# A change to a kernel

A Trainium2 kernel in raw Bass. Each change is traced through the code before it is run; then its result is given, and at the end why.

## The inputs

From the reference program:

~~~python
D_MODEL = 1024
BATCH = 1
SEQ = 512
DEPTH = 1
HGRN_KDIM = 128
HGRN_VDIM = 128
HGRN_HEADS = D_MODEL // HGRN_KDIM
HGRN_WIDTH = HGRN_HEADS * HGRN_KDIM
GLA_CHUNK = 64
SG_CHUNK = 128
SG_GROUP_CH = 128
SG_GROUPS = D_MODEL // SG_GROUP_CH
SG_WIDTH = SG_GROUPS * SG_GROUP_CH
IN_SPLITS = (HGRN_WIDTH, HGRN_WIDTH, HGRN_WIDTH, HGRN_WIDTH, HGRN_WIDTH,
             SG_WIDTH, SG_WIDTH, SG_WIDTH, D_MODEL, D_MODEL)
IN_WIDTH = 5 * HGRN_WIDTH + 3 * SG_WIDTH + 2 * D_MODEL
RMS_EPS = 1e-6
LN_EPS = 1e-5
LB_FLOOR = 1e-20
DEPTH_2 = 2
GRID_W = 64
CTX_LEN = 256
N_MIXERS = 2
BLK = 128
WINDOW = 128
ROPE_BASE = 10000.0
EPS = 1e-6
NEG_INF = -1e30
A_HEADS = 16
A_KV_HEADS = 4
A_GROUP = A_HEADS // A_KV_HEADS
A_HEAD_DIM = 64
A_WIDTH = A_HEADS * A_HEAD_DIM
A_KV_WIDTH = A_KV_HEADS * A_HEAD_DIM
A_IN = A_WIDTH + 2 * A_KV_WIDTH + A_WIDTH
B_HEADS = 16
B_NOPE = 64
B_ROPE = 32
B_V = 64
B_Q_RANK = 256
B_KV_RANK = 128
B_WIDTH = B_HEADS * B_V
_drawn_inputs = setup_inputs
def setup_inputs(seed=0):
    out = dict(first_inputs(seed))
    for name, value in second_inputs(seed + 1).items():
        if name != "x":
            out[name + "_2"] = value
    return out
def setup_inputs(seed=0):
    import zlib
    import numpy as np
    out = dict(_drawn_inputs(seed))
    spreads = {}
    factors = {'gnorm_w': 3.68,
     'ln_w': 5.623,
     'ln_b': 8.0,
     'b_s': 3.073,
     'norm_g_0_2': 8.0,
     'ada_b_0_2': 3.962,
     'a_sinks_0_2': 8.0,
     'norm_g_1_2': 8.0,
     'ada_b_1_2': 5.299,
     'b_q_norm_1_2': 8.0,
     'b_kv_norm_1_2': 8.0}
    for name, (base, spread) in spreads.items():
        noise = np.random.default_rng([zlib.crc32(name.encode()), seed]).standard_normal(out[name].shape)
        drawn = base * np.exp(spread * noise) if base else spread * noise
        out[name] = __import__('jax').numpy.asarray(drawn.astype(out[name].dtype))
    for name, factor in factors.items():
        out[name] = (out[name] * factor).astype(out[name].dtype)
    return out
~~~

## The kernel

This version passes the check below. Parts that the changes do not touch are left out, as marked.

~~~python
import concourse.bass as bass
from concourse import mybir
from contextlib import ExitStack
F32 = mybir.dt.float32
F32R = mybir.dt.float32r
U8 = mybir.dt.uint8
ACT = mybir.ActivationFunctionType
ALU = mybir.AluOpType
AX = mybir.AxisListType
P = 128
D = 1024
KT = D // P
S = 512
NT = S // P
C = 256
# ... lines 16 to 18 left out
STRIP = 256
# ... lines 20 to 23 left out
GELU_B = GELU_A * 0.044715
HEAD_STRIPS = ("q", "v", "ff", "ada", "fb", "i", "ga", "ada")
# ... lines 26 to 32 stand in the diff
ALL = C + S
NC = C // P
BLK = 128
NEG_INF = -1e30
EPS = 1e-6
class Phase:
    def __init__(self, before, iters, strips, counted=True):
# ... lines 40 to 42 left out
        self.k0 = before.k0 + before.iters * len(before.split) if before else 0
        self.a0 = before.a0 + before.iters * (len(before.strips) - len(before.split)) if before else 0
# ... lines 45 to 47 left out
        self.last = before.strips[-2:] if before else ()
# ... lines 49 to 61 left out
def block_kernel(nc, t):
    ctx = ExitStack()
    with ctx:
        place = {"at": (nc.sbuf_base + 63) // 64 * 64}
        def at(name, shape, dtype, offset):
            return nc.alloc_sbuf_tensor_at(name, shape, dtype, offset=offset)
        def region(nbytes):
            start = place["at"]
            place["at"] += (nbytes + 31) // 32 * 32
            assert place["at"] <= nc.sbuf_usable_end, place["at"] - nc.sbuf_usable_end
            return start
        KB = 1024
        r_raw, r_w = region(16 * KB), region(32 * KB)
        r_h, r_ya, r_yb = region(32 * KB), region(32 * KB), region(32 * KB)
        raw = at("raw", [P, 2, 2048], F32, r_raw)
# ... lines 77 to 80 left out
        ya_hi = at("ya_hi", [P, KT, S], F32R, r_ya)
        ya_lo = at("ya_lo", [P, KT, S], F32R, r_ya + 16 * KB)
# ... lines 83 to 102 left out
        r_tmp = region(8 * KB)
        r_s = region(20 * KB)
# ... lines 105 to 116 left out
        ident = at("ident", [P, P], F32, region(512))
# ... lines 118 to 120 left out
        yc_hi = at("yc_hi", [P, KT, C], F32R, r_yb + 16 * KB)
        yc_lo = at("yc_lo", [P, KT, C], F32R, r_yb + 24 * KB)
        q_all = at("q_all", [P, KT, ALL], F32, r_ya)
        va = at("va", [P, NC + NT, A_KV * A_HD], F32, r_ya + 24 * KB)
        k_all = at("k_all", [P, A_KV, ALL], F32, r_yb + 16 * KB)
        g_lat = at("g_lat", [P, KT, S], F32, r_vs)
        g_ctx = at("g_ctx", [P, KT, C], F32, r_s)
        c_tok = at("c_tok", [P, NC, D], F32, r_vs)
        xcT = at("xcT", [P, KT, C], F32, r_s + 8 * KB)
# ... lines 130 to 140 stand in the diff
        ckv_lo = at("ckv_lo", [P, ALL], F32R, r_ya + 11 * KB)
        cq = at("cq", [P, 2, S], F32, r_ya + 14 * KB)
# ... lines 143 to 146 left out
        vb = at("vb", [P, NC + NT, D], F32, r_yb)
        probT_b = at("probT_b", [P, 2, ALL], F32, r_yb + 24 * KB)
        q_b = at("q_b", [P, 2, S], F32, r_h + 16 * KB)
        k_b = at("k_b", [P, 2, ALL], F32, r_h + 20 * KB)
        prob_b = at("prob_b", [P, 2, ALL], F32, r_h + 26 * KB)
        o_b = at("o_b", [P, NT, D], F32, r_h)
# ... lines 153 to 181 left out
        cT = at("cT", [P, KT, 2], F32, region(64))
        v_stat = at("v_stat", [P, NT, 2], F32, r_mv)
# ... lines 184 to 190 stand in the diff
        def sem(name):
            return ctx.enter_context(nc.semaphore(name))
# ... lines 193 to 256 left out
        s_nh = sem("s_nh")
        s_nhh = sem("s_nhh")
        s_nhl = sem("s_nhl")
        s_nx = sem("s_nx")
# ... lines 261 to 267 stand in the diff
        s_tr = sem("s_tr")
        s_cpa = sem("s_cpa")
# ... lines 270 to 272 left out
        s_ot = sem("s_ot")
        s_og = sem("s_og")
# ... lines 275 to 285 left out
        IN = {n: i * D for i, n in enumerate(
# ... lines 287 to 299 left out
        a_out = Phase(a_g, 2, ("o", "o"))
        b_in = Phase(a_out, 1, ("cq", "kv"))
        b_g = Phase(b_in, 2, ("g", "g"))
# ... lines 303 to 321 stand in the diff
            return {2: 1, 4: 3, 5: 4, 6: 4}[n]
        def score_parts(keys):
            parts, col = [], 0
            for a, z in keys:
                while a < z:
                    n = min(z - a, S - col % S)
                    parts.append((col, a, n))
                    a, col = a + n, col + n
            return parts
        def k_of(a, slot, n=STRIP):
            return a[:, slot, 0:KT * n].rearrange("p (k n) -> p k n", k=KT)
        @block.sync
        def _(sp):
            sp.dma_start(x_tok[:, :, :], t["x"][0, :, :].rearrange("(n p) d -> p n d", p=P)).then_inc(s_x, 16)
# ... lines 336 to 342 left out
            def load(ph, it, s, src):
                n = ph.n(it, s)
                if s >= 2 or ph.last or not (isinstance(it, int) and it == 0):
                    kinds = (tuple(ph.strips[s - 2:s]) if s >= 2 else
                             tuple(ph.strips[-2:] if not (isinstance(it, int) and it == 0) else ph.last)[s:] + tuple(ph.strips[:s]))
                    splits = sum(k != "ada" for k in kinds)
                    if kinds[0] == "ada":
                        sp.wait_ge(s_ada, ph.a(it, s) - (2 - splits) + 1)
                    else:
                        sp.wait_ge(s_lo, ph.k(it, s) - splits + 1)
                for dst, part in src:
                    sp.dma_start(dst, part).then_inc(s_raw[s % 2], 16 * (2 // len(src)))
# ... lines 355 to 399 left out
            sp.wait_ge(s_ml, KT)
            sp.dma_start(c_tok[:, :, :], t["ctx_2"][0, :, :].rearrange("(n p) d -> p n d", p=P)).then_inc(s_in2, 16)
            sp.wait_ge(s_xt, 2 * KT)
            sp.dma_start(cos_a[:, :], t["cos_a"]).then_inc(s_taba, 16)
            sp.dma_start(sin_a[:, :], t["sin_a"]).then_inc(s_taba, 16)
            sp.dma_start(sink8[:, :], t["a_sinks_0_2"].partition_broadcast(P)).then_inc(s_taba, 16)
            def cols_of(w, c, n=STRIP):
                return w.rearrange("(k p) n -> p k n", p=P)[:, :, c:c + n]
            def plain(ph, w, c0):
                for it in range(ph.iters):
                    for s in range(2):
                        load(ph, it, s, [(k_of(raw, s % 2), cols_of(w, c0 + (2 * it + s) * STRIP))])
            plain(a_q, t["a_w_in_0_2"], 0)
            plain(a_kv, t["a_w_in_0_2"], A_HEADS * A_HD)
# ... lines 414 to 420 stand in the diff
            sp.wait_ge(s_free, b_in.t0)
            sp.dma_start(cos_b[0:B_QK, :], t["cos_b"]).then_inc(s_tabb, 16)
            sp.dma_start(sin_b[0:B_QK, :], t["sin_b"]).then_inc(s_tabb, 16)
# ... lines 424 to 432 left out
            for n in range(NT):
                sp.wait_ge(s_fe, 2 * n + 2)
# ... lines 435 to 437 left out
        def _(act):
# ... lines 439 to 589 left out
            def pair(k):
                return tmp[:, 2 * (k % 2):2 * (k % 2) + 2, :].rearrange("p a s -> p (a s)")
# ... lines 592 to 634 left out
            for n, (ph, it, s) in enumerate(seq):
# ... lines 636 to 639 left out
                if ph is a_kv and s == 0:
                    for j in range(2):
                        act.wait_ge(s_kk, j + 1)
                        for hh in range(2):
                            for d in range(2):
                                last = nc.scalar.activation(k_all[d * A_HD:(d + 1) * A_HD, 2 * j + hh, :],
                                                            pair(j)[hh * A_HD:(hh + 1) * A_HD, 0:ALL], ACT.Copy)
                        last.then_inc(s_kd, 1)
# ... lines 648 to 657 stand in the diff
            def turned(u, x, n, pT):
                act.wait_ge(s_tr, u + 1)
                if not (isinstance(u, int) and u < 2):
# ... lines 661 to 681 stand in the diff
                nc.scalar.activation(a, b, ACT.Copy)
                nc.scalar.activation(c, d, ACT.Copy).then_inc(s_nhh, 1)
# ... lines 684 to 688 left out
            act.wait_ge(s_nhl, 3 * KT)
            norm([[x1T[:, k, :]] for k in range(KT)], [None] * KT, S)
            parts([(h_hi[:, k, :], tmp[:, k % 2, :]) for k in range(KT)])
            act.wait_ge(s_nhl, 4 * KT)
# ... lines 693 to 702 left out
            act.wait_ge(s_nhl, 5 * KT + 3)
# ... lines 704 to 711 left out
            hi(b_v, 0, 1, (s_proj, b_v.t0))
# ... lines 713 to 721 stand in the diff
                    h, i = units[x]
                    exps(u, x, prob_b, ps[:, 2 * (x % 2):2 * (x % 2) + 2, :].rearrange("p a s -> p (a s)")[:, 0:ALL],
# ... lines 724 to 729 left out
            for k in range(KT):
                cnt["h"] += 1
                act.wait_ge(s_nh, cnt["h"])
                nc.scalar.activation(ya_hi[:, k, :], pair(k)[:, 0:S], ACT.Copy).then_inc(s_nhh, 1)
# ... lines 734 to 743 left out
        def _(pool):
# ... lines 745 to 793 left out
            def low(parts):
                cnt["h"] += 1
                pool.wait_ge(s_nhh, cnt["h"])
                for dst, src, high in parts:
                    last = nc.gpsimd.tensor_tensor(dst, src, high.bitcast(F32), ALU.subtract)
                last.then_inc(s_nhl, 1)
            def pair(k):
                return tmp[:, 2 * (k % 2):2 * (k % 2) + 2, :].rearrange("p a s -> p (a s)")
# ... lines 802 to 812 left out
            lo(a_q, 1, 0)
# ... lines 814 to 821 stand in the diff
            lo(b_in, 0, 1)
# ... lines 823 to 841 left out
        def _(dve):
            v = nc.vector
            chain = {"n": 0}
            def link(ins):
                chain["n"] = chain["n"] + 1
                ins.then_inc(s_dve, 1)
                dve.wait_ge(s_dve, chain["n"])
# ... lines 849 to 1062 left out
            def pair(k):
                return tmp[:, 2 * (k % 2):2 * (k % 2) + 2, :].rearrange("p a s -> p (a s)")
# ... lines 1065 to 1122 left out
            for j in range(2):
# ... lines 1124 to 1129 left out
                dve.sem_inc(s_free, 1)
            for j in range(2):
                dve.wait_ge(s_proj, a_kv.t(0, 1) + j + 1)
                dst = va[:, NC:NC + NT, :] if j == 0 else va[:, 0:NC, :]
                src = ps[:, 2 * j:2 * j + (2, 1)[j], :].rearrange("p a s -> p (a s)").rearrange("p (n c) -> p n c", c=STRIP)
                v.tensor_copy(dst, src).then_inc(s_free, 1)
            dve.wait_ge(s_kd, 2)
            for it in range(a_g.iters):
                for s in range(2):
                    for j in range(2):
                        m = 4 * it + 2 * s + j
# ... lines 1141 to 1172 stand in the diff
                dve.wait_ge(s_own, own["n"])
            own = {"n": 0}
            def turned(u, x, n, pT):
                dve.wait_ge(s_tr, u + 1)
                if not (isinstance(u, int) and u < 2):
# ... lines 1178 to 1241 stand in the diff
                v.scalar_tensor_tensor(x1T[:, k, :], ps[:, 2 * j, :], ada_a[:, 2, k, 0:1], x1T[:, k, :], ALU.mult, ALU.add)
                v.scalar_tensor_tensor(xcT[:, k, :], ps[:, 2 * j + 1, 0:C], ada_a[:, 2, k, 1:2], xcT[:, k, :],
                                       ALU.mult, ALU.add).then_inc(s_free, 1)
# ... lines 1245 to 1299 left out
                    last = v.tensor_copy(k_b[0:B_NOPE, b, 0:C], ps[0:B_NOPE, 7, 0:C])
                last.then_inc(s_upe, 1)
# ... lines 1302 to 1310 stand in the diff
                    link_s(v.reduce_max(a_small[:, x % 2, 0:1], src, AX.X))
                    v.tensor_scalar(a_small[:, x % 2, 1:2], a_small[:, x % 2, 0:1], -float(B_QK) ** -0.5, None,
                                    ALU.mult).then_inc(s_neg, 1)
                if 1 <= x <= len(units):
                    turned(u - 1, x - 1, NC + NT, probT_b)
                if x >= 2:
# ... lines 1317 to 1330 stand in the diff
                                       ALU.mult, ALU.add).then_inc(s_free, 1)
# ... lines 1332 to 1336 left out
        def _(pe):
            mm = nc.tensor.matmul
# ... lines 1339 to 1341 left out
            nc.tensor.transpose(ps[:, 3, 0:VROWS], vec_rows[0:VROWS, :], ident[0:VROWS, 0:VROWS]).then_inc(s_vt, 1)
# ... lines 1343 to 1577 left out
            def scores(u, parts):
                if not (isinstance(u, int) and u < 2):
                    pe.wait_ge(s_exp, u - 1)
                for col, q, k in parts:
                    n = k.shape[-1]
                    b = 2 * par(u) + col // S
                    last = mm(ps[:, b, col % S:col % S + n], q, k, start=True, stop=True)
                last.then_inc(s_sc, 1)
            par_of = [0]
            def par(u):
                return par_of[0] % 2
            def turn(u, p, n, prob):
                pe.wait_ge(s_exp, u + 1)
                if not (isinstance(u, int) and u < 1):
                    pe.wait_ge(s_cpa, u)
                    pe.wait_ge(s_cpd, u)
                a = in_banks(n)
                for b in range(n):
                    o = ps[:, 4, b * P:(b + 1) * P] if b < a else ps[:, 5, (b - a) * P:(b - a + 1) * P]
                    last = nc.tensor.transpose(o, prob[:, p, b * P:(b + 1) * P], ident[:, :])
                last.then_inc(s_tr, 1)
            def weigh(u, p, blocks, pT, val):
                pe.wait_ge(s_cpa, u + 1)
                pe.wait_ge(s_cpd, u + 1)
                if not (isinstance(u, int) and u < 1):
                    pe.wait_ge(s_oo, u)
# ... lines 1604 to 1641 stand in the diff
                    if k >= 2:
                        pe.wait_ge(s_og, c0 + k - 1)
                    for i in range(tiles):
                        lat = i >= tiles - NT
                        n = i - (tiles - NT) if lat else i
# ... lines 1647 to 1660 stand in the diff
            norm(KT, [C])
            project(b_in, 0, 0, 1, False)
            pe.wait_ge(s_nhl, 5 * KT)
# ... lines 1664 to 1717 left out
            for x in range(len(units) + 2):
                if x < len(units):
                    h, i = units[x]
# ... lines 1721 to 1739 stand in the diff
                for s in range(2):
# ... lines 1741 to 1761 left out
    row, col = np.arange(S) // 64, np.arange(S) % 64
# ... lines 1763 to 1773 left out
    mask_a = np.zeros((P, C + 3 * BLK), np.float32)
# ... lines 1775 to 1794 left out
~~~

## The check

Each version is built for the chip and then run in the instruction-level simulator with its race detector on. The run must end, and the outputs must be finite and agree with the reference within bounds. A version can fail by a data race, a semaphore race, a deadlock, NaN or inf, wrong values, a read of memory that it has not written, or a refusal by the build. The simulator fills memory that was never written with NaN and refuses most reads of bytes that still belong to an earlier tile.

## Change 1, to the kernel above

~~~diff
--- before.py
+++ after.py
@@ -26,7 +26,6 @@
 GATE_STRIPS = ("u|gb", "ada", "u|gb", "ada")
 MERGE_STRIPS = ("ma", "pa", "ada", "mb", "pb", "ada")
 OUT_STRIPS = ("o", "o")
-BUSY = (5, 3)
 A_HEADS, A_KV, A_HD, A_GROUP = 16, 4, 64, 4
 B_HEADS, B_NOPE, B_ROPE, B_V, B_QR, B_KVR = 16, 64, 32, 64, 256, 128
 B_QK = B_NOPE + B_ROPE
@@ -130,11 +129,30 @@
         cos_a = at("cos_a", [P, S], F32, r_s + 16 * KB)
         sin_a = at("sin_a", [P, S], F32, r_s + 18 * KB)
         mask_a = at("mask_a", [P, C + 3 * BLK], F32, r_s + 16 * KB)
-        o_tok = at("o_tok", [P, NC + NT, D], F32, r_h)
-        q_st = at("q_st", [P, 2, ALL], F32, r_h + 24 * KB)
-        k_st = at("k_st", [P, ALL], F32, r_yb)
-        prob_a = at("prob_a", [P, 2, ALL], F32, r_yb + 3 * KB)
-        probT_a = at("probT_a", [P, 2, ALL], F32, r_yb + 9 * KB)
+        q_sk = [at(f"q_sk{n}", [P, A_GROUP, ALL], F32R, r_h + 12 * KB * n) for n in range(2)]
+        kh_sk = [at(f"kh_sk{n}", [P, ALL], F32R, r_yb + 6 * KB * n) for n in range(2)]
+        kl_sk = [at(f"kl_sk{n}", [P, ALL], F32R, r_yb + 6 * KB * n + 3 * KB) for n in range(2)]
+        PROB = C + 3 * BLK
+        prob = [at(f"prob{n}", [P, PROB], F32, b + 4 * PROB * i) for n, (b, i) in enumerate(
+            [(r_h + 24 * KB, 0), (r_h + 24 * KB, 1), (r_h + 24 * KB, 2), (r_w + 8 * KB, 0), (r_w + 8 * KB, 1),
+             (r_w + 8 * KB, 2), (r_w + 24 * KB, 0), (r_w + 24 * KB, 1)])]
+        v_sk = [at(f"v_sk{n}", [P, A_KV, 2 * A_HD], F32R, b) for n, b in enumerate(
+            [r_yb + 12 * KB, r_yb + 14 * KB, r_yb + 28 * KB, r_yb + 30 * KB, r_w + 29 * KB, r_ya + 30 * KB])]
+        pT_hi = [at(f"pT_hi{n}", [P, S], F32R, r_tmp + 4 * KB * n) for n in range(2)]
+        pT_lo = [at(f"pT_lo{n}", [P, S], F32R, r_tmp + 4 * KB * n + 2 * KB) for n in range(2)]
+        o_low = [at(f"o_low{n}", [P, S], F32, r_ya + 24 * KB + 2 * KB * n) for n in range(2)]
+        A_QUADS = A_KV * (NC + NT)
+        m_neg = at("m_neg", [P, 4 * A_QUADS], F32, r_s + 16 * KB + 4 * PROB)
+        p_sum = at("p_sum", [P, 4 * A_QUADS], F32, r_s + 16 * KB + 4 * PROB + 384)
+        m_raw = at("m_raw", [P, 4 * A_QUADS], F32, r_s + 16 * KB + 4 * PROB + 768)
+        r_inv = at("r_inv", [P, 4 * A_QUADS], F32, r_s + 16 * KB + 4 * PROB + 1152)
+        r_two = at("r_two", [P, NC + NT, 2 * A_HEADS], F32R, r_w + 31 * KB)
+        sink_neg = at("sink_neg", [P, A_HEADS], F32, r_w + 31 * KB + 768)
+        sel = at("sel", [P, A_HEADS, A_HD], F32R, r_yb)
+        sel_one = at("sel_one", [P, A_HEADS], F32, r_yb + 4 * KB)
+        r_row = at("r_row", [P, ALL], F32R, r_yb + 6 * KB)
+        ga_hi = at("ga_hi", [P, KT, S], F32R, r_h)
+        ga_lo = at("ga_lo", [P, KT, S], F32R, r_h + 16 * KB)
         cq_hi = at("cq_hi", [P, 2, S], F32R, r_ya)
         cq_lo = at("cq_lo", [P, 2, S], F32R, r_ya + 4 * KB)
         ckv_hi = at("ckv_hi", [P, ALL], F32R, r_ya + 8 * KB)
@@ -184,7 +202,6 @@
         v_rstd = at("v_rstd", [P, NT], F32, r_mv + 32)
         v_bn = at("v_bn", [P, 2, 6], F32, r_mv + 64)
         sink8 = at("sink8", [P, A_HEADS], F32, region(64))
-        sink_st = at("sink_st", [P, 2 * A_GROUP], F32, region(32))
         mods = at("mods", [P, 2, KT], F32, region(64))
         a_small = at("a_small", [P, 2, 8], F32, region(64))
         ps = ctx.enter_context(nc.psum_tensor("ps", [P, 8, S], F32))
@@ -261,7 +278,27 @@
         s_sig2 = sem("s_sig2")
         s_kk = sem("s_kk")
         s_kd = sem("s_kd")
-        s_stage = sem("s_stage")
+        s_akh = sem("s_akh")
+        s_akl = sem("s_akl")
+        s_aqh = sem("s_aqh")
+        s_aql = sem("s_aql")
+        s_aqd = sem("s_aqd")
+        s_avh = sem("s_avh")
+        s_avl = sem("s_avl")
+        s_asc = sem("s_asc")
+        s_amax = sem("s_amax")
+        s_aneg = sem("s_aneg")
+        s_aexp = sem("s_aexp")
+        s_atr = sem("s_atr")
+        s_aph = sem("s_aph")
+        s_apl = sem("s_apl")
+        s_apv = sem("s_apv")
+        s_alow = sem("s_alow")
+        s_aout = sem("s_aout")
+        s_ayg = sem("s_ayg")
+        s_asink = sem("s_asink")
+        s_ainv = sem("s_ainv")
+        s_arow = sem("s_arow")
         s_sc = sem("s_sc")
         s_neg = sem("s_neg")
         s_exp = sem("s_exp")
@@ -303,19 +340,19 @@
         b_v = Phase(b_g, 1, ("v", "v"), counted=False)
         b_up = Phase(b_v, B_HEADS // 4, ("up", "up"), counted=False)
         b_out = Phase(b_up, 2, ("o", "o"))
-        A_UNITS = A_GROUP * (NC + NT)
-        B_UNITS = NT
-        def a_unit(i):
-            if i < NC:
-                return [(0, C)], [(0, C)]
-            lo, hi = max(i - 1, NC), min(i + 2, NC + NT)
-            keys = [(0, C), (lo * P, hi * P)]
-            m0 = C if i > NC else C + BLK
-            return keys, [(0, C), (m0, m0 + (hi - lo) * P)]
-        A_TILES = [(i, h) for i in range(NC + NT) for h in range(A_GROUP)]
-        def a_step(g, x):
-            gx, y = (g, x) if x >= 0 else (g - 1, x + A_UNITS)
-            return A_UNITS * g + x, gx, y, A_TILES[y][0], A_TILES[y][1]
+        def quad_blocks(i):
+            return list(range(NC)) + (list(range(max(i - 1, NC), min(i + 2, NC + NT))) if i >= NC else [])
+        QUADS = [(g, i) for g in range(A_KV) for i in range(NC + NT)]
+        BLOCKS = [[(g, b) for b in quad_blocks(i)] for g, i in QUADS]
+        FIRST = [sum(len(b) for b in BLOCKS[:x]) for x in range(A_QUADS + 1)]
+        def key_parts(k, i):
+            n, lo = P * len(quad_blocks(i)), max(i - 1, NC) * P
+            if i < NC or lo == C:
+                parts = [(c, k[:, c:min(c + S, n)]) for c in range(0, n, S)]
+            else:
+                both = bass.AP(tensor=k[:, :].tensor, offset=k[:, :].offset, ap=[k[:, :].ap[0], [lo, 2], [1, C]])
+                parts = [(0, both)] + ([(S, k[:, lo + C:lo + n - C])] if n > S else [])
+            return parts
         def blocks_of(keys):
             return [b for a, z in keys for b in range(a // P, z // P)]
         def in_banks(n):
@@ -414,7 +451,17 @@
             plain(a_g, t["a_w_in_0_2"], A_HEADS * A_HD + 2 * A_KV * A_HD)
             sp.wait_ge(s_free, a_g.t0)
             sp.dma_start(mask_a[:, :], t["mask_a"]).then_inc(s_mska, 16)
-            plain(a_out, t["a_w_o_0_2"], 0)
+            def out_strip(n):
+                load(a_out, n // 2, n % 2, [(k_of(raw, n % 2), cols_of(t["a_w_o_0_2"], n * STRIP))])
+            for n in range(3):
+                out_strip(n)
+            for g in range(1, A_KV):
+                for half in range(2):
+                    low, up_ = slice(half * A_HD, (half + 1) * A_HD), slice((1 - half) * A_HD, (2 - half) * A_HD)
+                    sp.wait_ge(s_aql, 2 * (g - 1) + half + 1)
+                    dst = q_sk[g % 2][:, :, :].rearrange("p (m h) s -> p m h s", h=2)[up_, :, half, :]
+                    sp.dma_start(dst.bitcast(F32), q_all[low, 2 * g:2 * g + 2, :]).then_inc(s_aqd, 16)
+            out_strip(3)
             load(b_in, 0, 0, [(k_of(raw, 0), cols_of(t["b_w_in_1_2"], 0))])
             load(b_in, 0, 1, [(k_of(raw, 1, B_KVR + B_ROPE), cols_of(t["b_w_in_1_2"], B_QR, B_KVR + B_ROPE))])
             plain(b_g, t["b_w_in_1_2"], B_QR + B_KVR + B_ROPE)
@@ -648,10 +695,8 @@
                 if ph is a_g:
                     for j in range(2):
                         gate_sig(ph, it, s, j, True)
-            def exps(u, x, prob, src, scale, small, sink=None):
+            def exps(u, x, prob, src, scale, small):
                 act.wait_ge(s_neg, u + 1)
-                if sink is not None:
-                    nc.scalar.activation(small[:, x % 2, 3:4], sink, ACT.Exp, bias=small[:, x % 2, 1:2])
                 n = src.shape[-1]
                 nc.scalar.activation(prob[:, x % 2, 0:n], src, ACT.Exp, bias=small[:, x % 2, 1:2], scale=scale,
                                      accum_out=small[:, x % 2, 2:3]).then_inc(s_exp, 1)
@@ -661,21 +706,48 @@
                     act.wait_ge(s_pv, u - 1)
                 w = in_banks(n) * P
                 nc.scalar.activation(pT[:, x % 2, 0:w], ps[:, 4, 0:w], ACT.Copy).then_inc(s_cpa, 1)
-            def a_group(g, xs, first=False):
-                for x in xs:
-                    if not (first and x < 1):
-                        u, _, y, i, _ = a_step(g, x - 1)
-                        turned(u, y, len(blocks_of(a_unit(i)[0])), probT_a)
-                    if x < A_UNITS:
-                        u, _, y, i, h = a_step(g, x)
-                        n = sum(z - a for a, z in a_unit(i)[0])
-                        exps(u, y, prob_a, prob_a[:, y % 2, 0:n], float(A_HD) ** -0.5, a_small, sink_st[:, h:h + 1])
+            def a_stage(g):
+                if g >= 2:
+                    act.wait_ge(s_asc, 4 * (NC + NT) * (g - 1))
+                nc.scalar.activation(kh_sk[g % 2][:, :], k_all[:, g, :], ACT.Copy).then_inc(s_akh, 1)
+                heads_of = q_sk[g % 2][:, :, :].rearrange("p (m h) s -> p m h s", h=2)
+                for half in range(2):
+                    r = slice(half * A_HD, (half + 1) * A_HD)
+                    nc.scalar.activation(heads_of[r, :, half, :], q_all[r, 2 * g:2 * g + 2, :], ACT.Copy).then_inc(s_aqh, 1)
+            def a_exp(x):
+                g, i = QUADS[x]
+                n = P * len(BLOCKS[x])
+                act.wait_ge(s_aneg, x + 1)
+                for h in range(A_GROUP):
+                    u = 4 * x + h
+                    p = prob[u % 8][:, 0:n]
+                    nc.scalar.activation(p, p, ACT.Exp, bias=m_neg[:, u:u + 1], scale=float(A_HD) ** -0.5,
+                                         accum_out=p_sum[:, u:u + 1]).then_inc(s_aexp, 1)
+            def a_high(x):
+                for c in range(FIRST[x], FIRST[x + 1]):
+                    act.wait_ge(s_atr, c + 1)
+                    if c >= 2:
+                        act.wait_ge(s_apv, c - 1)
+                    nc.scalar.activation(pT_hi[c % 2][:, :], ps[:, 4 + c % 2, :], ACT.Copy).then_inc(s_aph, 1)
+                if x == 0:
+                    act.wait_ge(s_avl, NC + NT)
+                act.wait_ge(s_apv, FIRST[x + 1])
+                if x >= 2:
+                    act.wait_ge(s_aout, x - 1)
+                nc.scalar.activation(o_low[x % 2][0:A_HD, :], ps[A_HD:P, 6 + x % 2, :], ACT.Copy).then_inc(s_alow, 1)
             act.wait_ge(s_free, a_out.t0)
-            a_group(0, range(A_UNITS), True)
-            with act.Fori(1, A_KV) as g:
-                a_group(g, range(A_UNITS))
-            a_group(A_KV - 1, (A_UNITS,))
-            gated = [(ya_hi[:, k, :], pair(k)[:, 0:S], yc_hi[:, k, :], pair(k)[:, S:ALL]) for k in range(KT)]
+            a_stage(0)
+            for b in range(NC + NT):
+                nc.scalar.activation(v_sk[b][:, :, 0:A_HD], va[:, b, :].rearrange("p (g c) -> p g c", c=A_HD),
+                                     ACT.Copy).then_inc(s_avh, 1)
+            for x in range(A_QUADS):
+                a_exp(x)
+                a_high(x)
+                if x % (NC + NT) == 2 and x // (NC + NT) + 1 < A_KV:
+                    a_stage(x // (NC + NT) + 1)
+            act.wait_ge(s_asink, 1)
+            nc.scalar.activation(m_raw[:, :], m_raw[:, :], ACT.Exp).then_inc(s_asink, 1)
+            gated = [(ga_hi[:, k, :], pair(k)[:, 0:S], yc_hi[:, k, :], pair(k)[:, S:ALL]) for k in range(KT)]
             for a, b, c, d in gated:
                 cnt["h"] += 1
                 act.wait_ge(s_nh, cnt["h"])
@@ -713,9 +785,8 @@
             for m in range(2):
                 hi(b_up, 0, m, (s_vb, (NC + NT) * (m + 1)))
             units = [(h, i) for h in range(B_HEADS) for i in range(NT)]
-            A_ALL = A_KV * A_UNITS
             for x in range(len(units) + 1):
-                u = A_ALL + x
+                u = x
                 if x >= 1:
                     turned(u - 1, x - 1, NC + NT, probT_b)
                 if x < len(units):
@@ -814,8 +885,41 @@
             lo(a_q, 1, 1)
             strips(a_kv, a_g)
             lo(a_out, 0, 0)
-            for k in range(KT):
-                low([(ya_lo[:, k, :], pair(k)[:, 0:S], ya_hi[:, k, :]), (yc_lo[:, k, :], pair(k)[:, S:ALL], yc_hi[:, k, :])])
+            def k_low(g):
+                pool.wait_ge(s_akh, g + 1)
+                nc.gpsimd.tensor_tensor(kl_sk[g % 2][:, :], k_all[:, g, :], kh_sk[g % 2][:, :].bitcast(F32),
+                                        ALU.subtract).then_inc(s_akl, 1)
+            def q_low(g):
+                heads_of = q_sk[g % 2][:, :, :].rearrange("p (m h) s -> p m h s", h=2)
+                for half in range(2):
+                    r = slice(half * A_HD, (half + 1) * A_HD)
+                    pool.wait_ge(s_aqh, 2 * g + half + 1)
+                    if half:
+                        pool.wait_ge(s_aql, 2 * g - 1)
+                    else:
+                        pool.wait_ge(s_akl, g + 1)
+                    for m in range(2):
+                        q = q_all[r, 2 * g + m, :]
+                        last = nc.gpsimd.tensor_tensor(q, q, heads_of[r, m, half, :].bitcast(F32), ALU.subtract)
+                    last.then_inc(s_aql, 1)
+            def gate_o(g):
+                pool.wait_ge(s_aout, (NC + NT) * (g + 1))
+                pool.wait_ge(s_aql, 2 * min(g + 1, A_KV - 1))
+                for m in (2 * g, 2 * g + 1):
+                    nc.gpsimd.tensor_tensor(q_all[:, m, C:ALL], q_all[:, m, C:ALL], g_lat[:, m, :], ALU.mult)
+                    nc.gpsimd.tensor_tensor(q_all[:, m, 0:C], q_all[:, m, 0:C], g_ctx[:, m, :], ALU.mult).then_inc(s_ayg, 1)
+            k_low(0)
+            for b in range(NC + NT):
+                pool.wait_ge(s_avh, b + 1)
+                nc.gpsimd.tensor_tensor(v_sk[b][:, :, A_HD:2 * A_HD], va[:, b, :].rearrange("p (g c) -> p g c", c=A_HD),
+                                        v_sk[b][:, :, 0:A_HD].bitcast(F32), ALU.subtract).then_inc(s_avl, 1)
+            for g in range(1, A_KV):
+                k_low(g)
+                q_low(g)
+                gate_o(g - 1)
+            gate_o(A_KV - 1)
+            for k in range(KT):
+                low([(ga_lo[:, k, :], pair(k)[:, 0:S], ga_hi[:, k, :]), (yc_lo[:, k, :], pair(k)[:, S:ALL], yc_hi[:, k, :])])
             for n in range(1, 4):
                 lo(a_out, n // 2, n % 2)
             lo(b_in, 0, 0)
@@ -1141,32 +1245,43 @@
                         dve.wait_ge(s_sig2, m + 1)
                         v.tensor_tensor(g_lat[:, m, :], ps[:, 2 * j, :], pair(j)[:, 0:S], ALU.mult)
                         v.tensor_tensor(g_ctx[:, m, :], ps[:, 2 * j + 1, 0:C], pair(j)[:, S:ALL], ALU.mult).then_inc(s_free, 1)
-            def peak_a(u, x, i, sink):
-                dve.wait_ge(s_sc, u + 1)
-                if not (isinstance(u, int) and u < 2):
-                    dve.wait_ge(s_tr, u - 1)
-                keys, cols_m = a_unit(i)
-                n = sum(z - a for a, z in keys)
-                src = ps[:, 2 * (x % 2):2 * (x % 2) + 2, :].rearrange("p a s -> p (a s)")[:, 0:n]
-                small = a_small[:, x % 2, :]
-                (a0, z0), rest = cols_m[0], cols_m[1:]
-                if rest and rest[0][0] == z0:
-                    cols_m = [(a0, rest[0][1])]
-                dst = prob_a[:, x % 2, 0:n]
-                return dst, src, small, cols_m, n
-            def max_a(u, x, i, h):
-                sink, minus = sink_st[:, h:h + 1], sink_st[:, A_GROUP + h:A_GROUP + h + 1]
-                dst, src, small, cm, n = peak_a(u, x, i, sink)
-                v.tensor_copy(small[:, 7:8], sink)
-                if len(cm) == 1:
-                    link_s(v.tensor_tensor_reduce(out=dst, in0=src, in1=mask_a[:, 0:n], scale=1.0, scalar=NEG_INF,
-                                                  op0=ALU.add, op1=ALU.max, accum_out=small[:, 0:1]))
-                else:
-                    mk = bass.AP(tensor=mask_a[:, :].tensor, offset=mask_a[:, :].offset,
-                                 ap=[mask_a[:, :].ap[0], [C + BLK, 2], [1, C]])
-                    link_s(v.tensor_tensor_reduce(out=dst.rearrange("p (a b) -> p a b", a=2), in0=src.rearrange("p (a b) -> p a b", a=2), in1=mk, scale=1.0, scalar=NEG_INF,
-                                                  op0=ALU.add, op1=ALU.max, accum_out=small[:, 0:1]))
-                v.tensor_scalar(small[:, 1:2], small[:, 0:1], -float(A_HD) ** -0.5, minus, ALU.mult, ALU.min).then_inc(s_neg, 1)
+            def a_max(x):
+                g, i = QUADS[x]
+                n = P * len(BLOCKS[x])
+                for h in range(A_GROUP):
+                    u = 4 * x + h
+                    dve.wait_ge(s_asc, u + 1)
+                    if x >= 2 and h == 0:
+                        dve.wait_ge(s_atr, FIRST[x - 1])
+                    src = ps[:, 2 * (u % 2):2 * (u % 2) + 2, :].rearrange("p a s -> p (a s)")[:, 0:n]
+                    out, peak = prob[u % 8][:, 0:n], m_raw[:, u:u + 1]
+                    if i == NC:
+                        mk = bass.AP(tensor=mask_a[:, :].tensor, offset=mask_a[:, :].offset,
+                                     ap=[mask_a[:, :].ap[0], [C + BLK, 2], [1, C]])
+                        v.tensor_tensor_reduce(out=out.rearrange("p (a b) -> p a b", a=2), in0=src.rearrange("p (a b) -> p a b", a=2),
+                                               in1=mk, scale=1.0, scalar=NEG_INF, op0=ALU.add, op1=ALU.max,
+                                               accum_out=peak).then_inc(s_amax, 1)
+                    else:
+                        v.tensor_tensor_reduce(out=out, in0=src, in1=mask_a[:, 0:n], scale=1.0, scalar=NEG_INF,
+                                               op0=ALU.add, op1=ALU.max, accum_out=peak).then_inc(s_amax, 1)
+                dve.wait_ge(s_amax, 4 * x + 4)
+                v.scalar_tensor_tensor(m_neg[:, 4 * x:4 * x + 4], m_raw[:, 4 * x:4 * x + 4], -float(A_HD) ** -0.5,
+                                       sink_neg[:, A_GROUP * g:A_GROUP * (g + 1)], ALU.mult, ALU.min).then_inc(s_aneg, 1)
+            def a_low(x):
+                g, i = QUADS[x]
+                for c in range(FIRST[x], FIRST[x + 1]):
+                    dve.wait_ge(s_aph, c + 1)
+                    if c >= 2:
+                        dve.wait_ge(s_apv, c - 1)
+                    v.tensor_tensor(pT_lo[c % 2][:, :], ps[:, 4 + c % 2, :], pT_hi[c % 2][:, :].bitcast(F32),
+                                    ALU.subtract).then_inc(s_apl, 1)
+                dve.wait_ge(s_alow, x + 1)
+                o4 = ps[0:A_HD, 6 + x % 2, :].rearrange("p (m h q) -> p m h q", m=2, h=2)
+                l4 = o_low[x % 2][0:A_HD, :].rearrange("p (m h q) -> p m h q", m=2, h=2)
+                for half in range(2):
+                    last = v.tensor_tensor(q_all[half * A_HD:(half + 1) * A_HD, 2 * g:2 * g + 2, i * P:(i + 1) * P],
+                                           o4[:, :, half, :], l4[:, :, half, :], ALU.add)
+                last.then_inc(s_aout, 1)
             def link_s(ins):
                 own["n"] = own["n"] + 1
                 ins.then_inc(s_own, 1)
@@ -1178,64 +1293,64 @@
                     dve.wait_ge(s_pv, u - 1)
                 a, w = in_banks(n) * P, n * P
                 v.tensor_copy(pT[:, x % 2, a:w], ps[:, 5, 0:w - a]).then_inc(s_cpd, 1)
-            def inverse(u, x, sink):
+            def inverse(u, x):
                 dve.wait_ge(s_exp, u + 1)
                 small = a_small[:, x % 2, :]
-                if sink:
-                    link_s(v.tensor_tensor(small[:, 4:5], small[:, 2:3], small[:, 3:4], ALU.add))
-                    link_s(v.reciprocal(small[:, 5:6], small[:, 4:5]))
-                else:
-                    link_s(v.reciprocal(small[:, 5:6], small[:, 2:3]))
+                link_s(v.reciprocal(small[:, 5:6], small[:, 2:3]))
             def weighed(u, x, dst):
                 dve.wait_ge(s_pv, u + 1)
                 v.tensor_scalar(dst, ps[:, 6, 0:A_HD], a_small[:, x % 2, 6:7], None, ALU.mult).then_inc(s_oo, 1)
-            def a_group(g, xs, first=False):
-                own["n"] = 0 if first else 4 * A_UNITS * g - 3 + (xs[0] > 0) * 4 * A_UNITS
-                for x in xs:
-                    if x == 0:
-                        if not first:
-                            dve.wait_ge(s_exp, A_UNITS * g)
-                        heads_g = sink8[:, bass.ds(A_GROUP * g, A_GROUP)]
-                        v.tensor_copy(sink_st[:, 0:A_GROUP], heads_g)
-                        v.tensor_scalar(sink_st[:, A_GROUP:2 * A_GROUP], heads_g, -1.0, None, ALU.mult)
-                        v.tensor_copy(q_st[:, :, :], q_all[:, bass.ds(2 * g, 2), :])
-                        v.tensor_copy(k_st[:, :], k_all[:, bass.ds(g, 1), :]).then_inc(s_stage, 1)
-                        dve.wait_ge(s_stage, g + 1)
-                    if x < A_UNITS:
-                        u, _, y, i, h = a_step(g, x)
-                        max_a(u, y, i, h)
-                    if not (first and x < 1) and x <= A_UNITS:
-                        u, _, y, i, _ = a_step(g, x - 1)
-                        turned(u, y, len(blocks_of(a_unit(i)[0])), probT_a)
-                    if not (first and x < 2):
-                        u, gx, y, i, h = a_step(g, x - 2)
-                        weighed(u, y, o_tok[:, i, bass.ds(A_GROUP * A_HD * gx + A_HD * h, A_HD)])
-                    if not (first and x < 1) and x <= A_UNITS:
-                        u, _, y, _, _ = a_step(g, x - 1)
-                        inverse(u, y, True)
-                        keep = a_small[:, y % 2, :]
-                        link_s(v.tensor_copy(keep[:, 6:7], keep[:, 5:6]))
             dve.wait_ge(s_mska, 16)
             dve.wait_ge(s_free, a_out.t0)
-            a_group(0, range(A_UNITS), True)
-            with dve.Fori(1, A_KV) as g:
-                a_group(g, range(A_UNITS))
-            a_group(A_KV - 1, (A_UNITS, A_UNITS + 1))
-            own["n"] = 4 * A_UNITS * A_KV
-            def gated(c0, ctx_):
+            link(v.tensor_scalar(sink_neg[:, :], sink8[:, :], -1.0, None, ALU.mult))
+            first_q = q_sk[0][:, :, :].rearrange("p (m h) s -> p m h s", h=2)
+            for half in range(2):
+                low, up_ = slice(half * A_HD, (half + 1) * A_HD), slice((1 - half) * A_HD, (2 - half) * A_HD)
+                dve.wait_ge(s_aqh, half + 1)
+                v.tensor_tensor(first_q[up_, :, half, :], q_all[low, 0:2, :], first_q[low, :, half, :].bitcast(F32),
+                                ALU.subtract).then_inc(s_aqd, 16)
+            for x in range(A_QUADS):
+                a_max(x)
+                if x:
+                    a_low(x - 1)
+            a_low(A_QUADS - 1)
+            dve.wait_ge(s_aexp, 4 * A_QUADS)
+            by_i = "p (g i h) -> p g i h"
+            v.tensor_tensor(m_raw[:, :].rearrange(by_i, g=A_KV, h=A_GROUP), m_neg[:, :].rearrange(by_i, g=A_KV, h=A_GROUP),
+                            sink8[:, :].rearrange("p (g h) -> p g h", h=A_GROUP).unsqueeze(2).to_broadcast([P, A_KV, NC + NT, A_GROUP]),
+                            ALU.add).then_inc(s_asink, 1)
+            link(v.tensor_tensor(sel_one[0:32, :], ident[0:32, 0:A_HEADS], ident[0:32, A_HEADS:2 * A_HEADS], ALU.add))
+            link(v.tensor_copy(sel[0:32, :, :], sel_one[0:32, :].unsqueeze(2).to_broadcast([32, A_HEADS, A_HD])))
+            dve.wait_ge(s_asink, 2)
+            link(v.tensor_tensor(r_inv[:, :], p_sum[:, :], m_raw[:, :], ALU.add))
+            link(v.reciprocal(r_inv[:, :], r_inv[:, :]))
+            inv4 = r_inv[:, :].rearrange(by_i, g=A_KV, h=A_GROUP)
+            two = r_two[:, :, :].rearrange("p i (o g h) -> p o g i h", o=2, g=A_KV)
+            link(v.tensor_copy(two[:, 0, :, :, :], inv4))
+            v.tensor_tensor(two[:, 1, :, :, :], inv4, two[:, 0, :, :, :].bitcast(F32), ALU.subtract).then_inc(s_ainv, 1)
+            dve.wait_ge(s_arow, 1)
+            link(v.tensor_copy(r_row[0:32, C:ALL], ps[0:32, 4, :]))
+            v.tensor_copy(r_row[0:32, 0:C], ps[0:32, 5, 0:C]).then_inc(s_arow, 1)
+            for k in range(KT):
+                dve.wait_ge(s_ot, k + 1)
+                if k == 0:
+                    dve.wait_ge(s_ayg, KT)
+                if k >= 2:
+                    dve.wait_ge(s_nhl, done["h"] - 1)
+                v.tensor_tensor(pair(k)[:, 0:S], ps[:, 2 * (k % 2), :], q_all[:, k, C:ALL], ALU.mult)
+                v.tensor_tensor(pair(k)[:, S:ALL], ps[:, 2 * (k % 2) + 1, 0:C], q_all[:, k, 0:C], ALU.mult).then_inc(s_nh, 1)
+                done["h"] += 1
+                dve.wait_ge(s_nh, done["h"])
+                dve.sem_inc(s_og, 1)
+            def gated(c0):
                 for k in range(KT):
                     dve.wait_ge(s_ot, c0 + k + 1)
                     if k >= 2:
                         dve.wait_ge(s_nhl, done["h"] - 1)
-                    last = v.tensor_tensor(pair(k)[:, 0:S], ps[:, 2 * (k % 2), :], g_lat[:, k, :], ALU.mult)
-                    if ctx_:
-                        link(last)
-                        last = v.tensor_tensor(pair(k)[:, S:ALL], ps[:, 2 * (k % 2) + 1, 0:C], g_ctx[:, k, :], ALU.mult)
-                    last.then_inc(s_nh, 1)
+                    v.tensor_tensor(pair(k)[:, 0:S], ps[:, 2 * (k % 2), :], g_lat[:, k, :], ALU.mult).then_inc(s_nh, 1)
                     done["h"] += 1
                     dve.wait_ge(s_nh, done["h"])
                     dve.sem_inc(s_og, 1)
-            gated(0, True)
             for k in range(KT):
                 j = k % 2
                 dve.wait_ge(s_proj, a_out.t0 + k + 1)
@@ -1302,9 +1417,8 @@
             for part in range(3):
                 up(0, part)
             units = [(h, i) for h in range(B_HEADS) for i in range(NT)]
-            A_ALL = A_KV * A_UNITS
             for x in range(len(units) + 2):
-                u = A_ALL + x
+                u = x
                 if x < len(units):
                     dve.wait_ge(s_sc, u + 1)
                     src = ps[:, 2 * (x % 2):2 * (x % 2) + 2, :].rearrange("p a s -> p (a s)")[:, 0:ALL]
@@ -1317,14 +1431,14 @@
                     h, i = units[x - 2]
                     weighed(u - 2, x - 2, o_b[:, i, h * B_V:(h + 1) * B_V])
                 if 1 <= x <= len(units):
-                    inverse(u - 1, x - 1, False)
+                    inverse(u - 1, x - 1)
                     keep = a_small[:, (x - 1) % 2, :]
                     link_s(v.tensor_copy(keep[:, 6:7], keep[:, 5:6]))
                 if x < len(units):
                     h, i = units[x]
                     if i < 3 and h + 1 < B_HEADS:
                         up(h + 1, i)
-            gated(KT, False)
+            gated(KT)
             for k in range(KT):
                 dve.wait_ge(s_proj, b_out.t0 + k + 1)
                 v.scalar_tensor_tensor(x1T[:, k, :], ps[:, k % 2, :], ada_b[:, 2, k, 0:1], x1T[:, k, :],
@@ -1604,38 +1718,63 @@
                 for i, b in enumerate(blocks):
                     last = mm(ps[:, 6, 0:A_HD], pT[:, p, i * P:(i + 1) * P], val(b), start=(i == 0), stop=(i == len(blocks) - 1))
                 last.then_inc(s_pv, 1)
-            def keep_busy(n, width=S):
-                for _ in range(n):
-                    mm(ps[:, 7, 0:width], q_all[:, 0, 0:P], q_all[:, 1, 0:width], start=True, stop=True)
-            def a_scores(g, x):
-                u, _, y, i, h = a_step(g, x)
-                r = slice(h % 2 * A_HD, (h % 2 + 1) * A_HD)
-                par_of[0] = y
-                if x == 0:
-                    pe.wait_ge(s_stage, g + 1)
-                scores(u, [(col, q_st[r, h // 2, i * P:(i + 1) * P], k_st[r, k0:k0 + n])
-                           for col, k0, n in score_parts(a_unit(i)[0])])
-            def a_group(g, xs, first=False):
-                for x in xs:
-                    if 0 < x < A_UNITS:
-                        a_scores(g, x)
-                    if first and x < 2:
-                        keep_busy(BUSY[x])
-                    elif x < A_UNITS:
-                        keep_busy(1, C)
-                    if not (first and x < 2):
-                        u, gx, y, i, h = a_step(g, x - 2)
-                        weigh(u, y % 2, blocks_of(a_unit(i)[0]), probT_a, lambda b: va[:, b, bass.ds(A_HD * gx, A_HD)])
-                    if not (first and x < 1) and x <= A_UNITS:
-                        u, _, y, i, _ = a_step(g, x - 1)
-                        turn(u, y % 2, len(blocks_of(a_unit(i)[0])), prob_a)
-                    if x == 0:
-                        a_scores(g, x)
-            pe.wait_ge(s_kd, 2)
-            a_group(0, range(A_UNITS), True)
-            with pe.Fori(1, A_KV) as g:
-                a_group(g, range(A_UNITS))
-            a_group(A_KV - 1, (A_UNITS, A_UNITS + 1))
+            def a_scores(x):
+                g, i = QUADS[x]
+                if i == 0:
+                    pe.wait_ge(s_akl, g + 1)
+                    pe.wait_ge(s_aqd, 32 * (g + 1))
+                for h in range(A_GROUP):
+                    u = 4 * x + h
+                    if u >= 2:
+                        pe.wait_ge(s_amax, u - 1)
+                    q = q_sk[g % 2][:, h, i * P:(i + 1) * P]
+                    for (c, kh), (_, kl) in zip(key_parts(kh_sk[g % 2], i), key_parts(kl_sk[g % 2], i)):
+                        n = min(S, P * len(BLOCKS[x]) - c)
+                        o = ps[:, 2 * (u % 2) + c // S, 0:n]
+                        mm(o, q, kh, start=True, stop=False)
+                        last = mm(o, q, kl, start=False, stop=True)
+                    last.then_inc(s_asc, 1)
+            def a_turn(x, c):
+                b = c - FIRST[x]
+                if b == 0:
+                    pe.wait_ge(s_aexp, 4 * x + 4)
+                if c >= 2:
+                    pe.wait_ge(s_apl, c - 1)
+                for h in range(A_GROUP):
+                    last = nc.tensor.transpose(ps[:, 4 + c % 2, h * P:(h + 1) * P],
+                                               prob[(4 * x + h) % 8][:, b * P:(b + 1) * P], ident[:, :])
+                last.then_inc(s_atr, 1)
+            def a_weigh(x, c):
+                g, b = BLOCKS[x][c - FIRST[x]]
+                if c == 0:
+                    pe.wait_ge(s_avl, NC + NT)
+                if c == FIRST[x] and x >= 2:
+                    pe.wait_ge(s_aout, x - 1)
+                pe.wait_ge(s_apl, c + 1)
+                o = ps[:, 6 + x % 2, :]
+                mm(o, v_sk[b][:, g, :], pT_hi[c % 2][:, :], start=(c == FIRST[x]), stop=False)
+                mm(o, v_sk[b][:, g, :], pT_lo[c % 2][:, :], start=False, stop=(c == FIRST[x + 1] - 1)).then_inc(s_apv, 1)
+            for x in range(A_QUADS + 1):
+                if x < A_QUADS:
+                    a_scores(x)
+                if x:
+                    for c in range(FIRST[x - 1], FIRST[x]):
+                        a_turn(x - 1, c)
+                        if c > FIRST[x - 1]:
+                            a_weigh(x - 1, c - 1)
+                    a_weigh(x - 1, FIRST[x] - 1)
+            pe.wait_ge(s_ainv, 1)
+            for i in range(NC + NT):
+                o = ps[0:2 * A_HEADS, 5, i * P:(i + 1) * P] if i < NC else ps[0:2 * A_HEADS, 4, (i - NC) * P:(i - NC + 1) * P]
+                last = nc.tensor.transpose(o, r_two[:, i, :].bitcast(F32), ident[:, :])
+            last.then_inc(s_arow, 1)
+            pe.wait_ge(s_arow, 2)
+            for k in range(KT):
+                if k >= 2:
+                    pe.wait_ge(s_og, k - 1)
+                pick = sel[0:2 * A_HEADS, 2 * k:2 * k + 2, :].rearrange("p a c -> p (a c)")
+                mm(ps[:, 2 * (k % 2), :], pick, r_row[0:2 * A_HEADS, C:ALL], start=True, stop=True)
+                mm(ps[:, 2 * (k % 2) + 1, 0:C], pick, r_row[0:2 * A_HEADS, 0:C], start=True, stop=True).then_inc(s_ot, 1)
             def gated(first, tiles, src, c0):
                 pe.wait_ge(s_oo, first)
                 for k in range(KT):
@@ -1647,14 +1786,12 @@
                         last = nc.tensor.transpose(ps[:, 2 * (k % 2) + (0 if lat else 1), n * P:(n + 1) * P],
                                                    src[:, i, k * P:(k + 1) * P], ident[:, :])
                     last.then_inc(s_ot, 1)
-            A_ALL = A_KV * A_UNITS
-            gated(A_ALL, NC + NT, o_tok, 0)
             pe.wait_ge(s_nhl, 3 * KT)
             pe.wait_ge(s_og, KT)
             for it in range(2):
                 for s in range(2):
                     for j in range(2):
-                        project2(a_out, it, s, j, (ya_hi, ya_lo), (yc_hi, yc_lo), slice(j * P, (j + 1) * P))
+                        project2(a_out, it, s, j, (ga_hi, ga_lo), (yc_hi, yc_lo), slice(j * P, (j + 1) * P))
             pe.wait_ge(s_free, b_in.t0)
             norm(KT, [S])
             project(b_in, 0, 0, 0, False, ready=(s_nhl, 3 * KT))
@@ -1721,19 +1858,18 @@
                     if i == 0:
                         pe.wait_ge(s_upe, 3 * h + 3)
                     par_of[0] = x
-                    scores(A_ALL + x, [(col, q_b[0:B_QK, h % 2, i * P:(i + 1) * P], k_b[0:B_QK, h % 2, k0:k0 + n])
+                    scores(x, [(col, q_b[0:B_QK, h % 2, i * P:(i + 1) * P], k_b[0:B_QK, h % 2, k0:k0 + n])
                                        for col, k0, n in score_parts([(0, ALL)])])
                 if x >= 2:
                     h, i = units[x - 2]
-                    weigh(A_ALL + x - 2, x % 2, list(range(NC + NT)), probT_b, lambda b: vb[:, b, h * B_V:(h + 1) * B_V])
+                    weigh(x - 2, x % 2, list(range(NC + NT)), probT_b, lambda b: vb[:, b, h * B_V:(h + 1) * B_V])
                 if 1 <= x <= len(units):
-                    turn(A_ALL + x - 1, (x - 1) % 2, NC + NT, prob_b)
+                    turn(x - 1, (x - 1) % 2, NC + NT, prob_b)
                 if x < len(units):
                     h, i = units[x]
                     if i < 3 and h + 1 < B_HEADS:
                         up(h + 1, i, x)
-            B_ALL = A_ALL + B_HEADS * NT
-            gated(B_ALL, NT, o_b, KT)
+            gated(B_HEADS * NT, NT, o_b, KT)
             pe.wait_ge(s_nhl, 6 * KT + 3)
             pe.wait_ge(s_og, 2 * KT)
             for it in range(2):
~~~

### Trace

1. Hunks in order.
   - Constants: `BUSY` goes.
   - Buffers: `q_sk`, `kh_sk`, `kl_sk`, eight `prob`, six `v_sk`, `pT_hi/lo`, `o_low`, statistics, `r_two`, `sel`, `r_row`, `ga_hi/lo` arrive. `sink_st` goes.
   - Semaphores: 21 `s_a*` replace `s_stage`.
   - Helpers: `QUADS`, `BLOCKS`, `FIRST`, `key_parts`.
   - sync: three `a_out` strips, six q DMAs, then strip 3.
   - scalar: `a_stage`, `a_exp`, `a_high`.
   - gpsimd: `k_low`, `q_low`, `gate_o`.
   - vector: `a_max`, `a_low`, the inverses, the gating.
   - tensor: `a_scores`, `a_turn`, `a_weigh`, the inverse broadcast.
   - Second attention counts from 0.

2. Do the new addresses collide?
   - `q_sk`: 4*768*4 = 12 KiB each, r_h 0..24K. Three `prob` of 2560 B end at r_h+31.5K.
   - r_w: `prob3..5` at 8K..15.5K, `prob6,7` at 24K..29K, `v_sk4` 29K..31K, `r_two` 768 B, `sink_neg` 64 B. All of this sits where 8 KiB strip slot 1 would be, if each half is 16 KiB (its declaration is left out). Slot 0 holds the prepared `a_out` strip.
   - r_yb: kh/kl 0..12K, `v_sk0,1` to 16K, `k_all` 16..28K, `v_sk2,3` to 32K.
   - r_ya: `q_all` 24K, `va` to 30K, `v_sk5` to 32K.
   - r_s+16K: mask 2560 + 4*384 = 4096 B, the exact end of the region.
   - `o_low` overlays `va`: the scalar engine waits `s_avl >= 6` before its first write, and those pool ops are the last readers. No live overlap.

3. `key_parts`.
   - i=0: one part of 256. i=2: 512 from column 0. i=3: lo=256, n=640, parts 0:512 and 512:640.
   - i=4: lo=384, pairs 0:256 and 384:640, then 640:768. i=5: lo=512, pairs 0:256 and 512:768, n=512.
   - Masks: i=2 uses 0:256 and 384:640; i=5 uses 0:512; i=3,4 use 0:640. These equal the old columns.
   - The two-run operand is [P,2,256] against a 512-wide output. Element counts agree and it stays in one bank; the Trainium skill does not say that the dims must match in form.

4. Are both precision halves of q right? Head 2m+half has its high part in its own partitions and the low part in the other 64. `k_all` holds each key head in both halves (`for d in range(2)`), so one contraction over 128 rows gives (hi+lo)·kh, and the second adds kl. Group 0 low parts come from the vector engine with both inputs on `low`, the same start quadrant, and 16+16 on `s_aqd`. Later groups take the DMA.

5. Can `s_aqd` be met by the wrong increments? Tensor waits 32, 64, 96, 128. Group 1 DMAs need `s_aql >= 1`, which needs `s_akh >= 2`, issued by `a_stage(1)` after quad 2, long after the wait for 32 passed. Group 2 needs `a_stage(2)` after quad 8, past the wait for 64. Group 3 likewise follows quad 14. Each wait covers the full total. The Trainium skill says to dedicate a DMA semaphore and have it 0 at its first DMA; here it stands at 32, and engine increments of 16 share it. That is a departure, but the ordering itself is single-valued; it stays a residual risk.

6. Slot reuse in q and k. `a_stage(2)` waits `s_asc >= 24`, all group 0 scores, before writing slot 0. `a_stage(3)` waits 48. Pool writes kl only after `s_akh`. `q_low` overwrites `q_all` after `s_aqh`; the DMA reads it after `s_aql`; `a_low` writes outputs there only after tensor waited for those DMAs. `gate_o(g)` waits `s_aout >= 6(g+1)`. Closed.

7. Score banks: u uses banks 2(u%2) and the next. Tensor waits `s_amax >= u-1`, so u-2 is read. `prob[u%8]`: quad x reuses quad x-2, and the wait is `s_atr >= FIRST[x-1]`, exactly the end of quad x-2. Exp runs after `s_aneg >= x+1`.

8. Transposed blocks: bank 4+c%2. The transpose waits `s_apl >= c-1`, so c-2 is read by both engines. Vector reads after `s_aph >= c+1`, so the two readers never share the bank in time. `pT_hi` and `pT_lo` writes wait `s_apv >= c-1`. Output bank 6+x%2 starts again after `s_aout >= x-1`. Scalar copies rows 64..127 after the last block, then vector reads rows 0..63 after `s_alow`. One `start` per quad bank, over all quadrants, then accumulation: right bits.

9. Is there a cycle of waits?
   - First trip: tensor scores 0, vector max 0, scalar exp 0; tensor scores 1 then turn 0, vector max 1 then low 0. The scalar high copy needs only the transpose.
   - Middle, x=6: scores 6 need `q_low(1)` and its DMAs, which precede `gate_o(0)` on pool; that gate waits for `a_low(5)`, behind `a_max(6)`. Runs.
   - Sync: strip 2 needs the strip 0 low part, which pool makes before attention; strip 3 comes after the last q DMA, and pool frees strip 1 after attention.
   - Last: `a_low(23)`, then `s_aexp >= 96`. No cycle.

10. Denominators. The final `m_neg` write is ordered through `s_aneg`, exp and `s_aexp`. m_raw = m_neg + sink, exp on scalar after `s_asink` 1, vector after 2. `r_two` columns are o*16+4g+h; `sel` picks rows h and 16+h; column pair 2k,2k+1 gives the two heads of chunk k. The broadcast `sink8` operand has three free dims, which fits the three 3-D patterns the Trainium skill gives for tensor_tensor on the Vector engine. Transposes write 32 rows of banks 4 and 5, and `s_arow` goes 1 then 2. `sel` over kh/kl slot 0 follows all scores.

11. `ga_hi/lo` now lie in r_h, where the next norm's `h_hi` goes. Does that write race the out projection? `h_hi` needs a norm over all eight `x1T` chunks, each updated after its `s_proj`, so every projection read has ended. `yc` over `k_all` and `v_sk` follows `s_nh`, after `s_ayg`. Also closed. `pair(k)` over `pT` follows `s_alow`, hence every `s_apv`.

12. Second attention: `s_sc`, `s_neg`, `s_exp`, `s_tr`, `s_cpa`, `s_pv`, `s_oo`, `s_own` are no longer raised by the first, so base 0 matches, and `gated(64,...)` waits `s_oo` 64. Skipped waits for u<2 had been met long before. The body of tensor's `up` is left out.

13. Weighing: no failing step was found. The riskiest new access is the low q half reaching `q_sk` by DMA on `s_aqd`, closed by `pe.wait_ge(s_aqd, 32 * (g + 1))`. What remains is builder acceptance of the split key operand and of the mixed semaphore. The forecast is a pass.

Verdict before the run: it passes the check (chance of passing: 76 in 100).

### Result

The version passed the check. It also gave the right result on a Trainium2 chip.

## Why change 1 passed

A near version failed with a data race:

~~~text
RaceCondition: Serialization hazard (Pool instruction with Q7 core 4 reading SBUF partitions 64-79 then Pool instruction with Q7 core 0 reading SBUF partitions 64-79): the earlier instruction is Pool instruction #133 and engine Pool is only synchronized with Pool instructions through #132 when the current instruction issues; two Q7 cores both reading, or both writing, the same 16 SBUF partitions at the same time can corrupt data and hang the Pool engine (seen on trn2 hardware). Make the Pool engine wait for the earlier instruction's completion before it issues the current one.
Earlier instruction:
[cut]
~~~

From that version to this one:

~~~diff
--- before.py
+++ after.py
@@ -895,4 +895,8 @@
                     r = slice(half * A_HD, (half + 1) * A_HD)
                     pool.wait_ge(s_aqh, 2 * g + half + 1)
+                    if half:
+                        pool.wait_ge(s_aql, 2 * g - 1)
+                    else:
+                        pool.wait_ge(s_akl, g + 1)
                     for m in range(2):
                         q = q_all[r, 2 * g + m, :]
@@ -901,4 +905,5 @@
             def gate_o(g):
                 pool.wait_ge(s_aout, (NC + NT) * (g + 1))
+                pool.wait_ge(s_aql, 2 * min(g + 1, A_KV - 1))
                 for m in (2 * g, 2 * g + 1):
                     nc.gpsimd.tensor_tensor(q_all[:, m, C:ALL], q_all[:, m, C:ALL], g_lat[:, m, :], ALU.mult)
~~~

The rule comes from the message: two Q7 cores may not both read, or both write, the same 16 partitions at once. It also rests on the settled map that counts cores from the operand's start partition.

`k_low(g)` covers all 128 partitions, so core 4 takes 64-79. In `q_low(g)`, half 1 starts at partition 64, so there core 0 takes 64-79. The near version had only the `s_aqh` wait between them, which follows scalar writes that do not wait for `k_low(g)`. Likely #133 is `k_low(1)` and the reader is the first half 1 subtraction; the message prints no source lines.

Here half 0 issues `pool.wait_ge(s_akl, g + 1)`, so `k_low(g)` has ended before either half. Half 1 adds `pool.wait_ge(s_aql, 2 * g - 1)`, which orders it after half 0.

The reverse change of map, half 1 and then the 128-partition `gate_o(g - 1)`, is closed by `pool.wait_ge(s_aql, 2 * min(g + 1, A_KV - 1))`. It waits for 2, 4 and 6 after groups 1, 2 and 3, exactly both halves of the group just done. That pair alone was not run without its wait, and the `s_aout` wait already implies it: `a_low(5)` follows `a_max(6)`, whose scores wait for the q DMAs, and those wait for `s_aql`; later groups repeat this.

The trace in hindsight. The forecast was right. Steps 6 and 9 supported it with slot reuse and the wait cycle.

The gap is an omission: no step maps Q7 cores onto partitions. Step 6 cites `s_aout >= 6(g+1)` for `gate_o` and omits its `s_aql` wait. Step 13 ranks the `s_aqd` DMA as riskiest, while the near version's run broke on Pool against Pool.

The result settles the doubts of steps 3, 5 and 13: the two-run key operand was accepted, and the mixed `s_aqd`, at 32 before its first DMA, passed the checker and gave a right chip result. That one run does not overturn the Trainium skill's rule on DMA semaphores. Step 2's strip slot size and step 12's `up` rested on left-out lines.

To carry over. When a change puts Pool instructions starting at partition 64 beside ones covering all 128, map each operand's Q7 cores from its start partition. At each change of map, in both directions, look for a Pool wait that shows or implies the earlier instruction's completion, or an explicit drain.
